# A change to a kernel

A Trainium2 kernel in Tile. Each change is traced through the code before it is run; then its result is given, and at the end why.

## The inputs

From the reference program:

~~~python
D_MODEL = 1024
BATCH = 1
SEQ = 256
DEPTH = 1
N_MEM = 256
EPS = 1e-6
GLA_HEADS = 4
GLA_DK = D_MODEL // 16
GLA_DV = D_MODEL // 8
GLA_RANK = 16
GLA_GATE_NORMALIZER = 16.0
GLA_CHUNK = 64
MOBA_HEADS = 4
MOBA_DH = D_MODEL // 16
MOBA_BLOCK = 256
MOBA_TOPK = 3
MOBA_QBLOCK = 128
MEM_HEADS = 4
MEM_DH = D_MODEL // 16
GLA_QK_W = GLA_HEADS * GLA_DK
GLA_V_W = GLA_HEADS * GLA_DV
MOBA_W = MOBA_HEADS * MOBA_DH
MEM_W = MEM_HEADS * MEM_DH
D_MIX = GLA_V_W + MOBA_W + MEM_W
IN_SPLITS = (GLA_QK_W, GLA_QK_W, GLA_V_W, GLA_V_W, GLA_RANK, MOBA_W, MOBA_W, MOBA_W, MEM_W)
D_IN = sum(IN_SPLITS)
N_GROUPS = 4
EXPERTS_PER_GROUP = 8
N_EXPERTS = N_GROUPS * EXPERTS_PER_GROUP
MOE_TOPK = 2
MOE_FF = D_MODEL // 2
MOE_BLOCK = 128
kernel_name = 'hymba_gla_moba_mem_hmoe_layer'
_drawn_inputs = setup_inputs
def setup_inputs(seed: int = 0) -> dict:
    key = jax.random.key(seed)
    ks = jax.random.split(key, 24)
    L = DEPTH
    def nrm(k, shape, fan_in):
        return jax.random.normal(k, shape, jnp.float32) * fan_in ** -0.5
    def gain(k, shape):
        return 1.0 + 0.02 * jax.random.normal(k, shape, jnp.float32)
    return {
        'x': jax.random.normal(ks[0], (BATCH, SEQ, D_MODEL), jnp.float32),
        'mem': jax.random.normal(ks[1], (BATCH, N_MEM, D_MODEL), jnp.float32),
        'attn_norm_g': gain(ks[2], (L, D_MODEL)),
        'mem_norm_g': gain(ks[3], (L, D_MODEL)),
        'w_in': nrm(ks[4], (L, D_MODEL, D_IN), D_MODEL),
        'w_gla_gk': nrm(ks[5], (L, GLA_RANK, GLA_QK_W), GLA_RANK),
        'b_gla_gk': 0.1 * jax.random.normal(ks[6], (L, GLA_QK_W), jnp.float32),
        'gla_out_norm_g': gain(ks[7], (L, GLA_DV)),
        'moba_q_norm_g': gain(ks[8], (L, MOBA_DH)),
        'moba_k_norm_g': gain(ks[9], (L, MOBA_DH)),
        'w_mem_kv': nrm(ks[10], (L, D_MODEL, 2 * MEM_W), D_MODEL),
        'mem_q_norm_g': gain(ks[11], (L, MEM_DH)),
        'mem_k_norm_g': gain(ks[12], (L, MEM_DH)),
        'w_out': nrm(ks[13], (L, D_MIX, D_MODEL), D_MIX),
        'ffn_norm_g': gain(ks[14], (L, D_MODEL)),
        'w_router_group': nrm(ks[15], (L, D_MODEL, N_GROUPS), D_MODEL),
        'b_router_group': 0.01 * jax.random.normal(ks[16], (L, N_GROUPS), jnp.float32),
        'w_router_expert': nrm(ks[17], (L, N_GROUPS, D_MODEL, EXPERTS_PER_GROUP), D_MODEL),
        'b_router_expert': 0.01 * jax.random.normal(ks[18], (L, N_GROUPS, EXPERTS_PER_GROUP), jnp.float32),
        'w_gate': nrm(ks[19], (L, N_EXPERTS, D_MODEL, MOE_FF), D_MODEL),
        'w_up': nrm(ks[20], (L, N_EXPERTS, D_MODEL, MOE_FF), D_MODEL),
        'w_down': nrm(ks[21], (L, N_EXPERTS, MOE_FF, D_MODEL), MOE_FF),
    }
def setup_inputs(seed=0):
    import zlib
    import numpy as np
    out = dict(_drawn_inputs(seed))
    spreads = {}
    factors = {'mem_norm_g': 8.0,
     'gla_out_norm_g': 25.131,
     'moba_q_norm_g': 29.929,
     'moba_k_norm_g': 29.432,
     'mem_q_norm_g': 8.0,
     'mem_k_norm_g': 8.0,
     'b_router_group': 62.178,
     'b_router_expert': 25.006,
     'b_gla_gk': 2.903,
     'ffn_norm_g': 8.0}
    for name, (base, spread) in spreads.items():
        noise = np.random.default_rng([zlib.crc32(name.encode()), seed]).standard_normal(out[name].shape)
        drawn = base * np.exp(spread * noise) if base else spread * noise
        out[name] = jnp.asarray(drawn.astype(out[name].dtype))
    for name, factor in factors.items():
        out[name] = (out[name] * factor).astype(out[name].dtype)
    return out
~~~

## The kernel

This version passes the check below. Parts that the changes do not touch are left out, as marked.

~~~python
from contextlib import ExitStack
import numpy as np
import concourse.bass as bass
import concourse.tile as tile
from concourse import mybir
from concourse.masks import make_identity
F32 = mybir.dt.float32
F32R = mybir.dt.float32r
BF16 = mybir.dt.bfloat16
I32 = mybir.dt.int32
U32 = mybir.dt.uint32
AF = mybir.ActivationFunctionType
# ... lines 13 to 15 left out
P = 128
T = 256
NT = T // P
D = 1024
KD = D // P
FF = 512
KF = FF // P
NE = 32
# ... lines 24 to 26 left out
NBLK = 16
EPS = 1e-6
BIG = 1e30
RING = 17
W4 = 4
LATE = 3
H4 = 4
SLOPES = [2.0 ** (-8.0 * (h + 1) / H4) for h in range(H4)]
def layer(tc, x, mem, attn_norm_g, mem_norm_g, w_in, w_gla_gk, b_gla_gk, gla_out_norm_g,
# ... lines 36 to 39 left out
    with ExitStack() as ctx:
        const = ctx.enter_context(tc.tile_pool(name="const", bufs=1))
        keep = ctx.enter_context(tc.tile_pool(name="keep", bufs=1))
        oh_pool = ctx.enter_context(tc.tile_pool(name="oh", bufs=2))
        ring = ctx.enter_context(tc.tile_pool(name="ring", bufs=RING))
        psum = ctx.enter_context(tc.tile_pool(name="psum", bufs=1, space=PSUM))
        fctx = ctx.enter_context(ExitStack())
        stage = fctx.enter_context(tc.tile_pool(name="stage", bufs=2))
        work = fctx.enter_context(tc.tile_pool(name="work", bufs=4))
        small = fctx.enter_context(tc.tile_pool(name="small", bufs=2))
        load = nc.sync.dma_start
        def bank(tag, name):
            return psum.tile([P, 512], F32, tag=tag, name=name, bufs=4 if tag == "mm" else 2)
        def slot(name, dtype=F32):
            return ring.tile([P, 2048], dtype, tag="chunk", name=name)
        def chunk(src, name, shape, v=None):
            v = slot(name) if v is None else v
            if len(shape) == 2:
                v = v.rearrange("p (a b) -> p a b", a=shape[0])
            else:
                v = v.rearrange("p (a b c) -> p a b c", a=shape[0], b=shape[1])
            load(out=v, in_=src)
            return v
        def load_rows(src, t, name):
# ... lines 64 to 73 stand in the diff
        nc.gpsimd.memset(mhalf, -0.5)
        hT = [slot(f"hT{n}", F32R).rearrange("p (a b) -> p a b", a=KD) for n in range(2)]
# ... lines 76 to 122 stand in the diff
        posm = keep.tile([P, NT, NE], F32, name="posm")
        gates = keep.tile([P, NT, NE], F32, name="gates")
        blk_pos = keep.tile([P, NT, NBLK], F32, name="blk_pos")
        blk_gate = keep.tile([P, NT, NBLK], F32, name="blk_gate")
        blk_e = keep.tile([P, NBLK], F32, name="blk_e")
        blk_n = keep.tile([P, 1], I32, name="blk_n")
        cur = keep.tile([P, 1], F32, name="cur")
        tot = keep.tile([P, NE], F32, name="tot")
        dec = keep.tile([P, 8], F32, name="dec")
        def batch_onehot(b):
            oh = oh_pool.tile([P, NT, EB, C], F32, name=f"oh{b}", tag="oh")
            nc.vector.tensor_tensor(oh, iota_s.unsqueeze(1).unsqueeze(1).to_broadcast([P, NT, EB, C]),
                                    posm[:, :, EB * b:EB * b + EB].unsqueeze(3).to_broadcast([P, NT, EB, C]),
                                    op=ALU.is_equal)
            return oh
        def rstd_of(ss, n, width, name):
            ms = small.tile([P, n], F32, name="ms_" + name, tag="ms")
            nc.vector.tensor_scalar(ms, ss, 1.0 / width, EPS, op0=ALU.mult, op1=ALU.add)
            r = small.tile([P, n], F32, name="rs_" + name, tag="rs")
            nc.gpsimd.tensor_tensor(r, ms, mhalf[:, 0:n], op=ALU.pow)
            return r
        def split(src, hi, lo):
            nc.scalar.copy(hi, src)
            nc.vector.tensor_tensor(lo, src, hi.bitcast(F32), op=ALU.subtract)
        PASSES = ((0, 0), (0, 1), (1, 0))
        def split_w(src, name):
            n = src.shape[1]
# ... lines 150 to 179 stand in the diff
            for _, k in pattern:
                n *= k
            ti = scr[:, 0:n]
            nc.gpsimd.iota(ti, pattern=pattern, base=base, channel_multiplier=cm)
            nc.gpsimd.tensor_copy(dst, ti)
            return dst
        iota_s = iota(const.tile([P, C], F32, name="iota_s"), [[1, C]], base=1)
        iota_b = iota(const.tile([P, P], F32, name="iota_b"), [[1, P]], base=1)
        iota_e = iota(const.tile([P, NE], F32, name="iota_e"), [[1, NE]])
        iota_g = iota(const.tile([P, NE], F32, name="iota_g"), [[1, 4], [0, 8]])
        amask = const.tile([P, P], I32, name="amask")
        nc.gpsimd.memset(amask, 1)
        nc.gpsimd.affine_select(out=amask, in_=amask, pattern=[[1, P]], base=0, channel_multiplier=-1,
                                compare_op=ALU.is_ge, fill=0)
        nc.gpsimd.memset(amask[0:64, 64:128], 0)
        ltri = const.tile([P, P], BF16, name="ltri")
        nc.gpsimd.memset(ltri, 1.0)
        nc.gpsimd.affine_select(out=ltri, in_=ltri, pattern=[[1, P]], base=-1, channel_multiplier=-1,
# ... lines 198 to 260 stand in the diff
            qn = work.tile([P, 512], F32, name="qn_" + name, tag="w2")[:, 0:64 * n]
            nc.scalar.activation(qn, ps, AF.Square)
            ss = small.tile([P, n], F32, name="ss_" + name, tag="ss")
            nc.vector.tensor_reduce(ss, qn.rearrange("p (a b) -> p a b", b=64), axis=AX.X, op=ALU.add)
            r = rstd_of(ss, n, 64, name)
            nc.vector.tensor_tensor(qn.rearrange("p (a b) -> p a b", b=64), ps.rearrange("p (a b) -> p a b", b=64),
                                    r.unsqueeze(2).to_broadcast([P, n, 64]), op=ALU.mult)
            return qn
        def heads_T(qns, n, g0, dst, name):
            for t, qn in enumerate(qns):
                pt = bank("tr", f"ptn_{name}{t}").rearrange("p (a b) -> p a b", a=4)
                for j in range(n // 2):
                    nc.tensor.transpose(pt[:, j], qn[:, P * j:P * j + P], ident)
                a = n // 4
                nc.vector.tensor_tensor(dst[:, :, P * t:P * t + P].rearrange("p (a b) c -> p a b c", a=a),
                                        pt[:, 0:n // 2].rearrange("p (a b) c -> p a b c", a=a),
                                        graw[:, g0:g0 + a].unsqueeze(2).unsqueeze(3).to_broadcast([P, a, 2, P]),
                                        op=ALU.mult)
# ... lines 279 to 330 stand in the diff
            pe = work.tile([P, 4, T], F32, name="pe_" + name, tag="w4", bufs=W4)
            if mask_t is not None:
                sm = pe
                rel = work.tile([P, T], F32, name=f"rel{t}", tag="w2")
                iota(rel, [[-1, T]], base=P * t, cm=1)
                nc.gpsimd.affine_select(out=rel, in_=rel, pattern=[[-1, T]], base=P * t, channel_multiplier=1,
                                        compare_op=ALU.is_ge, fill=BIG * 1e3)
                for h in range(H4):
                    nc.vector.scalar_tensor_tensor(sm[:, h, 0:n], rel[:, 0:n], -8.0 * SLOPES[h],
                                                   sc[h % 2][:, h // 2], op0=ALU.mult, op1=ALU.add)
                nc.vector.tensor_reduce(nm, sm[:, :, 0:n], axis=AX.X, op=ALU.max, negate=True)
                srcs = [sm[:, h, 0:n] for h in range(H4)]
            else:
                for par in range(2):
                    nc.vector.tensor_reduce(nm[:, par:4:2], sc[par], axis=AX.X, op=ALU.max, negate=True)
                srcs = [sc[h % 2][:, h // 2] for h in range(H4)]
            nc.vector.tensor_scalar(nm, nm, 0.125, None, op0=ALU.mult)
            for h in range(H4):
                nc.scalar.activation(pe[:, h, 0:n], srcs[h], AF.Exp, bias=nm[:, h:h + 1], scale=0.125,
                                     accum_out=den[:, h:h + 1])
            rd = small.tile([P, 4], F32, name="rd_" + name, tag="rd")
            nc.vector.reciprocal(rd, den)
            for h in range(H4):
                nc.vector.tensor_scalar(pe[:, h, 0:n], pe[:, h, 0:n], rd[:, h:h + 1], None, op0=ALU.mult)
            for jb in range(n // P):
                pt = bank("tr", f"ptp_{name}{jb}").rearrange("p (a b) -> p a b", a=4)
                for h in range(H4):
                    nc.tensor.transpose(pt[:, h], pe[:, h, P * jb:P * jb + P], ident)
                nc.scalar.copy(pT[:, jb, :, P * t:P * t + P], pt)
        def scores(qT, kT, t, n, name):
            ps = [bank("at", f"ps_{name}{par}").rearrange("p (a b) -> p a b", a=2)[:, :, 0:n] for par in range(2)]
            for pr in range(2):
                for par in range(2):
                    s = slice(64 * par, 64 * par + 64)
                    nc.tensor.matmul(ps[par][:, pr], qT[s, pr, P * t:P * t + P], kT[s, pr, 0:n], start=True, stop=True)
            return ps
        def pv(vals, pT, causal, k0, name):
            for pr in range(2):
                po = bank("at", f"po_{name}{pr}")[:, 0:T]
                for jb in range(NT):
                    j0 = P * jb if causal else 0
                    for par in range(2):
                        h = 2 * pr + par
                        d = slice(64 * par, 64 * par + 64)
                        nc.tensor.matmul(po[d, j0:T], vals[:, jb, 64 * h:64 * h + 64], pT[:, jb, h, j0:T],
                                         start=(jb == 0), stop=(jb == 1), skip_group_check=True)
                split(po, mix[1][:, 0, k0 + pr], mix[1][:, 1, k0 + pr])
        mbP = keep.tile([P, NT, H4, T], F32, name="mbP", tag="xn")
# ... lines 379 to 390 stand in the diff
            po = bank("mm", f"po_g{t}")
            for h in range(H4):
                nc.tensor.matmul(po[:, P * h:P * h + P], aT[h % 2][:, 2 * t + h // 2], vg[:, t, P * h:P * h + P],
                                 start=(h == 0), stop=False, skip_group_check=True)
            for pr in range(2):
                for cc in range(2):
                    c = 2 * t + cc
                    if c > 0:
                        nc.tensor.matmul(po[64 * cc:64 * cc + 64, 256 * pr:256 * pr + 256],
                                         qd[:, pr, 64 * c:64 * c + 64], st[c][:, pr], start=False, stop=True,
                                         skip_group_check=True)
            po_g.append(po)
        on = [sg1[:, 512 + 512 * t:1024 + 512 * t] for t in range(NT)]
        for t in range(NT):
            sq = work.tile([P, 512], F32, name=f"sq_g{t}", tag="w2")
            nc.scalar.activation(sq, po_g[t], AF.Square)
            ss = small.tile([P, 4], F32, name=f"ss_g{t}", tag="ss")
            nc.vector.tensor_reduce(ss, sq.rearrange("p (a b) -> p a b", b=P), axis=AX.X, op=ALU.add)
            r = rstd_of(ss, 4, P, f"g{t}")
# ... lines 410 to 416 stand in the diff
            softmax_T(scores(mqT, mkT, t, T, f"mm{t}"), T, None, mmP, t, f"mm{t}")
        for t, ps in enumerate(proj(w_r, hT, "p_r")):
            rs = work.tile([P, 512], F32, name=f"rs{t}", tag="w2")
            nc.scalar.activation(rs, ps, AF.Silu)
            nc.vector.tensor_tensor(on[t], on[t], rs, op=ALU.mult)
            pt = bank("tr", f"pt_g{t}").rearrange("p (a b) -> p a b", a=4)
            for h in range(H4):
                nc.tensor.transpose(pt[:, h], on[t][:, P * h:P * h + P], ident)
            tg = work.tile([P, 4, P], F32, name=f"tg_g{t}", tag="w2")
            nc.scalar.activation(tg, pt, AF.Copy, scale=gno)
# ... lines 427 to 433 stand in the diff
            wp = split_w(w_o[(k // 2 + 2) % 4][:, k % 2:k % 2 + 1], name)
            for t in ts:
                for half in range(2):
                    for n, (a, b) in enumerate(PASSES):
                        nc.tensor.matmul(po[t][half], mix[k // 4][:, a, k % 4, P * t:P * t + P],
                                         wp[b][:, 0, 512 * half:512 * half + 512],
# ... lines 440 to 456 stand in the diff
            xT = stage.tile([P, KD, P], F32, name=f"xT{t}", tag="hi")
# ... lines 458 to 470 stand in the diff
            return v.to_broadcast([P, NT, n])
        iota_e2, iota_g2 = (v.unsqueeze(1).to_broadcast([P, NT, NE]) for v in (iota_e, iota_g))
        gm = sm_tile([P, NT, 8], "gm")
        gi = sm_tile([P, NT, 8], "gi", U32)
        for t in range(NT):
            nc.vector.max(gm[:, t], lg[:, t, 0:8])
            nc.vector.max_index(gi[:, t], gm[:, t], lg[:, t, 0:8])
# ... lines 478 to 482 left out
        nc.vector.scalar_tensor_tensor(le, pen, -BIG, lg[:, :, 8:40], op0=ALU.mult, op1=ALU.add)
# ... lines 484 to 495 left out
        nc.vector.tensor_tensor(sel, s0, s1, op=ALU.add)
        pp = bank("at", "pp")
        nc.tensor.matmul(pp[:, 0:32], ltri, sel[:, 0], start=True, stop=True)
        nc.tensor.matmul(pp[:, 32:64], ones, sel[:, 0], start=True, stop=False)
        nc.tensor.matmul(pp[:, 32:64], ltri, sel[:, 1], start=False, stop=True)
        nc.vector.scalar_tensor_tensor(posm, pp[:, 0:64].rearrange("p (a b) -> p a b", a=NT), 1.0, sel,
# ... lines 502 to 508 stand in the diff
        den = sm_tile([P, NT], "dng")
        ex4 = sm_tile([P, NT, 4], "ex4")
        exl = sm_tile([P, NT, NE], "exl")
        for t in range(NT):
            nc.scalar.activation(ex4[:, t], lg[:, t, 0:4], AF.Exp, bias=ng[:, t, 0:1], accum_out=den[:, t:t + 1])
            nc.scalar.activation(exl[:, t], le[:, t], AF.Exp, bias=ng[:, t, 1:2])
        nc.vector.tensor_tensor(exl, exl, sel, op=ALU.mult)
        den2 = sm_tile([P, NT], "den2")
        nc.vector.tensor_reduce(den2, exl, axis=AX.X, op=ALU.add)
        nc.vector.tensor_tensor(den2, den2, den, op=ALU.mult)
        nc.vector.reciprocal(den, den2)
        nc.vector.tensor_tensor(gates, exl, wide(den.unsqueeze(2), NE), op=ALU.mult)
        pt = bank("at", "ptot")
        nc.tensor.matmul(pt[:, 0:32], ones, sel[:, 0], start=True, stop=False)
# ... lines 523 to 530 stand in the diff
        def gather(oh, name):
            xg = ex.tile([P, KD, P], F32, name="xg_" + name, tag="xg", bufs=1)
            pgs = [bank("tr", f"pg_{name}{q}").rearrange("p (a b) -> p a b", a=4) for q in range(2)]
            for t in range(NT):
                for q in range(2):
                    for j in range(4):
                        nc.tensor.matmul(pgs[q][:, j], xn[:, t, 4 * q + j], oh[:, t], start=(t == 0 and j == 0),
                                         stop=(t == NT - 1), skip_group_check=True)
            for q in range(2):
                nc.vector.tensor_tensor(xg[:, 4 * q:4 * q + 4], pgs[q],
                                        g_ffn[:, 4 * q:4 * q + 4].unsqueeze(2).to_broadcast([P, 4, P]), op=ALU.mult)
            return xg
        def swiglu_T(pg, pu, name):
            sg = ex.tile([P, FF], F32, name="sg_" + name, tag="sg", bufs=1)
            nc.scalar.activation(sg, pg, AF.Silu)
            nc.vector.tensor_tensor(sg, sg, pu, op=ALU.mult)
            ph = bank("tr", "ph_" + name).rearrange("p (a b) -> p a b", a=4)
# ... lines 548 to 552 left out
        def spread(ohg, name):
            ps = bank("tr", "pst_" + name)[:, 0:T]
# ... lines 555 to 559 left out
        def combine(sT, pdn, name, cols):
# ... lines 561 to 563 left out
            for t in range(NT):
                pc = bank("at", f"pc_{name}{t}{cols}")[:, 0:n]
# ... lines 566 to 576 left out
        tiles = {}
# ... lines 578 to 600 left out
        def batch(b, final=False):
# ... lines 602 to 631 left out
            else:
                prefetch(len(loads))
                for c in range(8):
# ... lines 635 to 643 left out
                    if c in (3, 5, 6, 7):
                        c0 = {3: 0, 5: 4}.get(c, c) * P
# ... lines 646 to 648 left out
        def overflow_blocks():
# ... lines 650 to 662 left out
            shp = [P, NBLK, NE]
# ... lines 664 to 688 left out
        def overflow():
            nblk = nc.values_load(blk_n[0:1, 0:1], min_val=0, max_val=NBLK)
            with tc.For_i(0, nblk, 1):
# ... lines 692 to 715 left out
                for i in range(KD):
                    for w, ps in ((w_gate, pg), (w_up, pu)):
                        wt = ex.tile([P, 1, FF], F32, name="ovw", tag="y", bufs=2)
                        src = w[0, bass.ds(e, 1)].rearrange("e (p i) f -> p e i f", i=KD)
# ... lines 720 to 723 left out
                for i in range(KF):
                    for half in range(2):
                        wt = ex.tile([P, 1, FF], F32, name="ovw", tag="y", bufs=2)
                        src = w_down[0, bass.ds(e, 1)].rearrange("e (i p) n -> p e i n", p=P)
# ... lines 728 to 742 left out
def kernel(**inputs):
# ... lines 744 to 747 left out
    for name in _INS:
        a = np.ascontiguousarray(inputs[name])
        arrays[f"in_{name}_dram"] = a
        args.append(nc.dram_tensor(f"in_{name}_dram", a.shape, mybir.dt.from_np(a.dtype), kind="ExternalInput").ap())
    args.append(nc.dram_tensor("out_0_dram", (1, T, D), F32, kind="ExternalOutput").ap())
# ... lines 753 to 756 left out
~~~

## The check

Each version is built for the chip and then run in the instruction-level simulator with its race detector on. The run must end, and the outputs must be finite and agree with the reference within bounds. A version can fail by a data race, a semaphore race, a deadlock, NaN or inf, wrong values, a read of memory that it has not written, or a refusal by the build. The simulator fills memory that was never written with NaN and refuses most reads of bytes that still belong to an earlier tile. Tile gives a tile its slot at its first write; tiles of one tag take their slots in the order in which the code first writes them, while other ready work may be reordered; a deadlock over slots is found when the kernel is built.

## Change 1, to the kernel above

~~~diff
--- before.py
+++ after.py
@@ -64,10 +64,6 @@
             r = work.tile([P, D], F32, name=name, tag="w4", bufs=W4)
             load(out=r, in_=src[0, P * t:P * t + P])
             return r
-        def load_p8(src, name):
-            t = const.tile([P, KD], F32, name=name)
-            load(out=t, in_=src[0].rearrange("(p i) -> p i", i=KD))
-            return t
         ident = const.tile([P, P], F32, name="ident")
         make_identity(nc, ident)
         mhalf = const.tile([P, 8], F32, name="mhalf")
@@ -76,47 +72,57 @@
         memT = [slot(f"memT{n}", F32R).rearrange("p (a b) -> p a b", a=KD) for n in range(2)]
         sg0, sg1, sh0, sh1 = slot("sg0"), slot("sg1"), slot("sh0"), slot("sh1")
         mix = [slot(f"mix{n}", F32R).rearrange("p (a b c) -> p a b c", a=2, b=4) for n in range(2)]
-        nc.vector.memset(sg0, 0.0)
-        nc.vector.memset(sg1, 0.0)
-        for s in (sh0, sh1):
+        for s in (sg0, sg1, sh0, sh1):
             nc.gpsimd.memset(s[:, 0:1], 0.0)
         for s in [m[:, 0, 0, 0:2] for m in mix] + [m[:, 0, 0:2] for m in hT + memT]:
             nc.gpsimd.memset(s.bitcast(F32), 0.0)
-        win = w_in[0].rearrange("(p i) e -> p i e", i=KD)
+        win = w_in[0].rearrange("(i p) e -> p i e", p=P)
+        def win_half(src, c0, name, h):
+            return chunk(src[:, 4 * h:4 * h + 4, c0:c0 + 512], f"{name}{h}", (4, 512))
         def win_chunk(src, c0, name):
-            return [chunk(src[:, 4 * h:4 * h + 4, c0:c0 + 512], f"{name}{h}", (4, 512)) for h in range(2)]
+            return [win_half(src, c0, name, h) for h in range(2)]
+        def load_gain(g, name):
+            t = work.tile([P, D], F32, name=name, tag="gain", bufs=1)
+            load(out=t, in_=g[0:1, :].broadcast_to([P, D]))
+            return t
         x2 = keep.tile([P, NT, D], F32, name="x2")
-        for t in range(NT):
-            load(out=x2[:, t], in_=x[0, P * t:P * t + P])
-        g_attn = load_p8(attn_norm_g, "g_attn")
+        load(out=x2[:, 0], in_=x[0, 0:P])
+        g_attn = load_gain(attn_norm_g, "g_attn")
+        load(out=x2[:, 1], in_=x[0, P:T])
+        w_mb = win_chunk(win, 1552, "w_mb")
         wlr = const.tile([P, KD, 16], F32, name="wlr")
         load(out=wlr, in_=win[:, :, 1536:1552])
-        w_qk = win_chunk(win, 0, "w_qk")
+        w_qk = [win_half(win, 0, "w_qk", 0)]
+        mems = [load_rows(mem, 0, "mem0")]
+        w_qk.append(win_half(win, 0, "w_qk", 1))
         wgk = work.tile([16, 256], F32, name="wgk", tag="w2")
         load(out=wgk, in_=w_gla_gk[0])
         bgk = const.tile([P, 2], F32, name="bgk")
         load(out=bgk, in_=b_gla_gk[0].rearrange("(n p) -> p n", p=P))
+        mems.append(load_rows(mem, 1, "mem1"))
+        g_mem = load_gain(mem_norm_g, "g_mem")
         graw = const.tile([P, 4], F32, name="graw")
         for c, g in enumerate((moba_q_norm_g, moba_k_norm_g, mem_q_norm_g, mem_k_norm_g)):
             for half in range(2):
-                load(out=graw[64 * half:64 * half + 64, c:c + 1], in_=g[0].rearrange("(p o) -> p o", o=1))
-        w_mb = win_chunk(win, 1552, "w_mb")
-        g_mem = load_p8(mem_norm_g, "g_mem")
+                nc.gpsimd.dma_start(out=graw[64 * half:64 * half + 64, c:c + 1], in_=g[0].rearrange("(p o) -> p o", o=1))
         w_v = win_chunk(win, 512, "w_v")
-        g_ffn = load_p8(ffn_norm_g, "g_ffn")
         gno = const.tile([P, 1], F32, name="gno")
         load(out=gno, in_=gla_out_norm_g[0].rearrange("(p o) -> p o", o=1))
+        g_ffn = const.tile([P, KD], F32, name="g_ffn")
+        load(out=g_ffn, in_=ffn_norm_g[0].rearrange("(p i) -> p i", i=KD))
+        w_kv = win_chunk(w_mem_kv[0].rearrange("(i p) e -> p i e", p=P), 0, "w_kv")
         wr = const.tile([P, KD, 40], F32, name="wr")
         nc.gpsimd.memset(wr[:, :, 4:8], 0.0)
-        load(out=wr[:, :, 0:4], in_=w_router_group[0].rearrange("(p i) g -> p i g", i=KD))
+        load(out=wr[:, :, 0:4], in_=w_router_group[0].rearrange("(i p) g -> p i g", p=P))
         for g in range(4):
-            load(out=wr[:, :, 8 + 8 * g:16 + 8 * g], in_=w_router_expert[0, g].rearrange("(p i) e -> p i e", i=KD))
+            load(out=wr[:, :, 8 + 8 * g:16 + 8 * g], in_=w_router_expert[0, g].rearrange("(i p) e -> p i e", p=P))
         br = const.tile([P, 40], F32, name="br")
         nc.gpsimd.memset(br[:, 4:8], -BIG)
         load(out=br[:, 0:4], in_=b_router_group[0:1, :].broadcast_to([P, 4]))
         load(out=br[:, 8:40], in_=b_router_expert.rearrange("l g e -> l (g e)").broadcast_to([P, 32]))
+        gfn = const.tile([P, KD], F32, name="gfn")
+        load(out=gfn, in_=ffn_norm_g[0].rearrange("(i p) -> p i", p=P))
         w_e = win_chunk(win, 2064, "w_e")
-        w_kv = win_chunk(w_mem_kv[0].rearrange("(p i) e -> p i e", i=KD), 0, "w_kv")
         w_r = win_chunk(win, 1024, "w_r")
         w_o = [chunk(w_out[0, 256 * c:256 * c + 256].rearrange("(k p) n -> p k n", p=P), f"w_o{c}", (2, D))
                for c in (2, 3, 0, 1)]
@@ -150,30 +156,23 @@
             parts = [stage.tile([P, n, 1024 // n], F32R, name=f"{name}_{k}", tag=k) for k in ("hi", "lo")]
             split(src, *parts)
             return parts
-        def norm(src, name):
+        def norm(src, g, name):
             junk = work.tile([P, D], BF16, name="junk_" + name, tag="w2")
             ss = small.tile([P, 1], F32, name="ss_" + name, tag="ss")
             nc.scalar.activation(junk, src, AF.Square, accum_out=ss)
             r = rstd_of(ss, 1, D, name)
-            xh = work.tile([P, KD, P], F32, name="xh_" + name, tag="w4", bufs=W4)
-            nc.vector.tensor_scalar(xh, src.rearrange("p (q i) -> p i q", i=KD), r, None, op0=ALU.mult)
+            xh = work.tile([P, D], F32, name="xh_" + name, tag="w4", bufs=W4)
+            nc.vector.scalar_tensor_tensor(xh, src, r, g, op0=ALU.mult, op1=ALU.mult)
             return xh
-        def norm_T(xh, t, g, dst, name):
+        def norm_T(xh, t, dst, name):
             for q in range(2):
                 pt = bank("tr", f"pt_{name}{q}").rearrange("p (a b) -> p a b", a=4)
                 for j in range(4):
-                    nc.tensor.transpose(pt[:, j], xh[:, 4 * q + j], ident)
-                tg = work.tile([P, 4, P], F32, name=f"tg_{name}{q}", tag="w2")
-                nc.vector.tensor_tensor(tg, pt, g[:, 4 * q:4 * q + 4].unsqueeze(2).to_broadcast([P, 4, P]), op=ALU.mult)
-                split(tg, *(d[:, 4 * q:4 * q + 4, P * t:P * t + P] for d in dst))
-        cmask = const.tile([P, 8, 64], BF16, name="cmask")
-        nc.vector.memset(cmask, 1.0)
-        nc.vector.memset(cmask[:, :, 0:1], 0.0)
-        wl = work.tile([P, KD, P], F32, name="wl", tag="w4", bufs=W4)
-        nc.vector.memset(wl, 0.0)
-        xhs = [norm(x2[:, t], f"x{t}") for t in range(NT)]
-        for t in range(NT):
-            norm_T(xhs[t], t, g_attn, hT, f"x{t}")
+                    nc.tensor.transpose(pt[:, j], xh[:, 512 * q + P * j:512 * q + P * j + P], ident)
+                split(pt, *(d[:, 4 * q:4 * q + 4, P * t:P * t + P] for d in dst))
+        xhs = [norm(x2[:, t], g_attn, f"x{t}") for t in range(NT)]
+        for t in range(NT):
+            norm_T(xhs[t], t, hT, f"x{t}")
         scr = const.tile([P, T], I32, name="scr")
         def iota(dst, pattern, base=0, cm=0):
             n = 1
@@ -198,63 +197,15 @@
                                 compare_op=ALU.is_ge, fill=0.0)
         ones = const.tile([P, P], BF16, name="ones")
         nc.gpsimd.memset(ones, 1.0)
-        pqk = [bank("mm", f"pqk{n}").rearrange("p (a b) -> p a b", a=2) for n in range(2)]
-        for pc in range(4):
-            wp = split_w(w_qk[pc // 2][:, 2 * (pc % 2):2 * (pc % 2) + 2], f"wqk{pc}")
-            for ii in range(2):
-                i = 2 * pc + ii
-                for m in range(4):
-                    for n, (a, b) in enumerate(PASSES):
-                        nc.tensor.matmul(pqk[m // 2][:, m % 2], wp[b][:, ii, P * m:P * m + P], hT[a][:, i],
-                                         start=(i == 0 and n == 0 and m % 2 == 0), stop=(i == KD - 1 and n == 2),
-                                         skip_group_check=True)
-        nc.vector.tensor_copy(wl[:, :, 0:16], wlr)
-        wl2 = split_w(wl, "wl")
-        plr = bank("at", "plr")[:, 0:T]
-        for i in range(KD):
-            for n, (a, b) in enumerate(PASSES):
-                nc.tensor.matmul(plr, wl2[b][:, i], hT[a][:, i], start=(i == 0 and n == 0),
-                                 stop=(i == KD - 1 and n == 2))
-        lrT = work.tile([16, T], F32, name="lrT", tag="w2")
-        nc.scalar.copy(lrT, plr[0:16])
-        pz = bank("at", "pz").rearrange("p (a b) -> p a b", a=2)
-        for pr in range(2):
-            nc.tensor.matmul(pz[:, pr], wgk[:, P * pr:P * pr + P], lrT, start=True, stop=True)
-        pq, pk = pqk
-        shp = sh0.rearrange("p (n a b) -> p n a b", n=4, a=2)
-        zabs, gl = shp[:, 0], shp[:, 1]
-        for pr in range(2):
-            nc.scalar.activation(zabs[:, pr], pz[:, pr], AF.Abs, bias=bgk[:, pr:pr + 1])
-            nc.vector.tensor_scalar(gl[:, pr], pz[:, pr], bgk[:, pr:pr + 1], 0.0, op0=ALU.add, op1=ALU.min)
-        nc.scalar.activation(zabs, zabs, AF.Exp, scale=-1.0)
-        nc.scalar.activation(zabs, zabs, AF.Ln, bias=1.0)
-        nc.vector.tensor_tensor(gl, gl, zabs, op=ALU.subtract)
-        cumf, leftf = shp[:, 2], shp[:, 3]
-        cum = cumf.rearrange("p a (c b) -> p (a c) b", b=64)
-        left = leftf.rearrange("p a (c b) -> p (a c) b", b=64)
-        nc.vector.tensor_tensor_scan(cumf.rearrange("p a b -> p (a b)"), cmask.rearrange("p a b -> p (a b)"),
-                                     gl.rearrange("p a b -> p (a b)"), 0.0, op0=ALU.mult, op1=ALU.add)
-        e1 = work.tile([P, 2, T], F32, name="e1", tag="w2")
-        nc.scalar.activation(e1, cumf, AF.Exp, scale=1.0 / 16)
-        nc.vector.tensor_copy(dec, e1.rearrange("p a (c b) -> p (a c) b", b=64)[:, :, 63])
-        e2, e3 = zabs, gl
-        nc.scalar.activation(e2, cumf, AF.Exp, scale=-1.0 / 16)
-        nc.vector.tensor_tensor(left, cum[:, :, 63:64].to_broadcast([P, 8, 64]), cum, op=ALU.subtract)
-        nc.scalar.activation(e3, leftf, AF.Exp, scale=1.0 / 16)
-        qd, ki, ke = [
-            sg0[:, 512 * n:512 * n + 512].rearrange("p (a b) -> p a b", a=2) for n in range(3)]
-        nc.vector.scalar_tensor_tensor(qd, pq, 0.125, e1, op0=ALU.mult, op1=ALU.mult)
-        nc.vector.tensor_tensor(ki, pk, e2, op=ALU.mult)
-        nc.vector.tensor_tensor(ke, pk, e3, op=ALU.mult)
         def proj(wc, src, name):
             ps = [bank("mm", f"{name}{t}") for t in range(NT)]
-            for pc in range(4):
-                wp = split_w(wc[pc // 2][:, 2 * (pc % 2):2 * (pc % 2) + 2], f"{name}w{pc}")
-                for ii in range(2):
-                    i = 2 * pc + ii
-                    for t in range(NT):
+            for h in range(2):
+                wps = [split_w(wc[h][:, 2 * c:2 * c + 2], f"{name}w{h}{c}") for c in range(2)]
+                for t in range(NT):
+                    for ii in range(4):
+                        i = 4 * h + ii
                         for n, (a, b) in enumerate(PASSES):
-                            nc.tensor.matmul(ps[t], src[a][:, i, P * t:P * t + P], wp[b][:, ii],
+                            nc.tensor.matmul(ps[t], src[a][:, i, P * t:P * t + P], wps[ii // 2][b][:, ii % 2],
                                              start=(i == 0 and n == 0), stop=(i == KD - 1 and n == 2))
             return ps
         def head_norm(ps, n, name):
@@ -279,52 +230,71 @@
         mbT = sh1[:, 0:1024].rearrange("p (a b) -> p a b", a=4)
         vg = sh1[:, 1024:2048].rearrange("p (a b) -> p a b", a=NT)
         mbn = [head_norm(ps, 8, f"mb{t}") for t, ps in enumerate(proj(w_mb, hT, "p_mb"))]
-        for t in range(NT):
-            norm_T(norm(load_rows(mem, t, f"mem{t}"), f"m{t}"), t, g_mem, memT, f"m{t}")
-        for t, ps in enumerate(proj(w_v, hT, "p_v")):
-            nc.scalar.copy(vg[:, t], ps)
+        wl = [work.tile([P, KD, 16], F32R, name=f"wl{n}", tag="w2") for n in range(2)]
+        split(wlr, *wl)
+        plr = bank("at", "plr")[:, 0:32].rearrange("p (a b) -> p a b", a=NT)
+        for t in range(NT):
+            for i in range(KD):
+                for n, (a, b) in enumerate(PASSES):
+                    nc.tensor.matmul(plr[:, t], hT[a][:, i, P * t:P * t + P], wl[b][:, i],
+                                     start=(t == 0 and i == 0 and n == 0), stop=(i == KD - 1 and n == 2),
+                                     skip_group_check=True)
+        lr = small.tile([P, NT, 16], F32, name="lr", bufs=1)
+        nc.scalar.copy(lr, plr)
+        ptl = bank("tr", "pt_lr")[0:16, 0:T]
+        for t in range(NT):
+            nc.tensor.transpose(ptl[:, P * t:P * t + P], lr[:, t], ident)
+        lrT = work.tile([16, T], F32, name="lrT", tag="w2")
+        nc.scalar.copy(lrT, ptl)
+        pz = bank("at", "pz").rearrange("p (a b) -> p a b", a=2)
+        for pr in range(2):
+            nc.tensor.matmul(pz[:, pr], wgk[:, P * pr:P * pr + P], lrT, start=True, stop=True)
+        cmask = work.tile([P, 8, 64], BF16, name="cmask", tag="w2")
+        nc.gpsimd.memset(cmask, 1.0)
+        nc.gpsimd.memset(cmask[:, :, 0:1], 0.0)
+        shp = sh0.rearrange("p (n a b) -> p n a b", n=4, a=2)
+        zabs, gl = shp[:, 0], shp[:, 1]
+        for pr in range(2):
+            nc.scalar.activation(zabs[:, pr], pz[:, pr], AF.Abs, bias=bgk[:, pr:pr + 1])
+            nc.vector.tensor_scalar(gl[:, pr], pz[:, pr], bgk[:, pr:pr + 1], 0.0, op0=ALU.add, op1=ALU.min)
+        nc.scalar.activation(zabs, zabs, AF.Exp, scale=-1.0)
+        nc.scalar.activation(zabs, zabs, AF.Ln, bias=1.0)
+        nc.vector.tensor_tensor(gl, gl, zabs, op=ALU.subtract)
+        cumf, leftf = shp[:, 2], shp[:, 3]
+        cum = cumf.rearrange("p a (c b) -> p (a c) b", b=64)
+        left = leftf.rearrange("p a (c b) -> p (a c) b", b=64)
+        nc.vector.tensor_tensor_scan(cumf.rearrange("p a b -> p (a b)"), cmask.rearrange("p a b -> p (a b)"),
+                                     gl.rearrange("p a b -> p (a b)"), 0.0, op0=ALU.mult, op1=ALU.add)
+        e1 = work.tile([P, 2, T], F32, name="e1", tag="w2")
+        nc.scalar.activation(e1, cumf, AF.Exp, scale=1.0 / 16)
+        nc.vector.tensor_copy(dec, e1.rearrange("p a (c b) -> p (a c) b", b=64)[:, :, 63])
+        e2, e3 = zabs, gl
+        nc.scalar.activation(e2, cumf, AF.Exp, scale=-1.0 / 16)
+        nc.vector.tensor_tensor(left, cum[:, :, 63:64].to_broadcast([P, 8, 64]), cum, op=ALU.subtract)
+        nc.scalar.activation(e3, leftf, AF.Exp, scale=1.0 / 16)
+        pqk = [bank("mm", f"pqk{n}").rearrange("p (a b) -> p a b", a=2) for n in range(2)]
+        for pc in range(4):
+            wp = split_w(w_qk[pc // 2][:, 2 * (pc % 2):2 * (pc % 2) + 2], f"wqk{pc}")
+            for ii in range(2):
+                i = 2 * pc + ii
+                for m in range(4):
+                    for n, (a, b) in enumerate(PASSES):
+                        nc.tensor.matmul(pqk[m // 2][:, m % 2], wp[b][:, ii, P * m:P * m + P], hT[a][:, i],
+                                         start=(i == 0 and n == 0 and m % 2 == 0), stop=(i == KD - 1 and n == 2),
+                                         skip_group_check=True)
+        pq, pk = pqk
+        qd, ki, ke = [
+            sg0[:, 512 * n:512 * n + 512].rearrange("p (a b) -> p a b", a=2) for n in range(3)]
+        nc.vector.scalar_tensor_tensor(qd, pq, 0.125, e1, op0=ALU.mult, op1=ALU.mult)
+        nc.vector.tensor_tensor(ki, pk, e2, op=ALU.mult)
+        nc.vector.tensor_tensor(ke, pk, e3, op=ALU.mult)
+        zero = nc.gpsimd.memset
+        zero(sg0[:, 1536:2048], 0.0)
+        for c in range(4):
+            zero(sg1[:, 512 * c:512 * c + 512], 0.0)
+        for t in range(NT):
+            norm_T(norm(mems[t], g_mem, f"m{t}"), t, memT, f"m{t}")
         heads_T(mbn, 8, 0, mbT, "mb")
-        ken = left.rearrange("p a b -> p (a b)").rearrange("p (a b c) -> p a b c", a=NT, b=2)
-        pt = bank("tr", "pt_ke").rearrange("p (a b) -> p a b", a=4)
-        for t in range(NT):
-            for pr in range(2):
-                nc.tensor.transpose(pt[:, 2 * t + pr], ke[:, pr, P * t:P * t + P], ident)
-        nc.scalar.copy(ken.rearrange("p a b c -> p (a b) c"), pt)
-        aT = [s.rearrange("p (a b) -> p a b", a=4) for s in (sg0[:, 1536:2048], sg1[:, 0:512])]
-        pa = [bank("at", f"pa{par}").rearrange("p (a b) -> p a b", a=4) for par in range(2)]
-        for t in range(NT):
-            for pr in range(2):
-                for par in range(2):
-                    s = slice(64 * par, 64 * par + 64)
-                    nc.tensor.matmul(pa[par][:, 2 * t + pr], ki[s, pr, P * t:P * t + P], qd[s, pr, P * t:P * t + P],
-                                     start=True, stop=True)
-        for par in range(2):
-            nc.vector.copy_predicated(aT[par], amask.unsqueeze(1).to_broadcast([P, 4, P]), pa[par])
-        st = [None] + [sg1[:, 512 * c:512 * c + 512].rearrange("p (a b) -> p a b", a=2) for c in (1, 2, 3)]
-        pd = [bank("mm", f"pd{c}").rearrange("p (a b) -> p a b", a=2) for c in range(3)]
-        for cs in ((0, 1), (2,)):
-            for pr in range(2):
-                for c in cs:
-                    s = slice(64 * (c % 2), 64 * (c % 2) + 64)
-                    nc.tensor.matmul(pd[c][:, pr], ken[s, c // 2, pr], vg[s, c // 2, 256 * pr:256 * pr + 256],
-                                     start=True, stop=True)
-        for c in range(3):
-            for pr in range(2):
-                for par in range(2):
-                    d = slice(64 * par, 64 * par + 64)
-                    f = slice(P * par, P * par + P)
-                    if c == 0:
-                        nc.vector.tensor_copy(st[1][d, pr, f], pd[c][d, pr, f])
-                    else:
-                        nc.vector.scalar_tensor_tensor(
-                            st[c + 1][d, pr, f], st[c][d, pr, f], dec[d, 4 * pr + c:4 * pr + c + 1],
-                            pd[c][d, pr, f], op0=ALU.mult, op1=ALU.add)
-        vb = zabs.rearrange("p a b -> p (a b)").rearrange("p (a b) -> p a b", a=NT)
-        mqT = gl
-        mqn = []
-        for t, ps in enumerate(proj(w_e, hT, "p_e")):
-            nc.scalar.copy(vb[:, t], ps[:, 0:256])
-            mqn.append(head_norm(ps[:, 256:512], 4, f"mq{t}"))
         def softmax_T(sc, n, mask_t, pT, t, name):
             nm = small.tile([P, 4], F32, name="nm_" + name, tag="nm")
             den = small.tile([P, 4], F32, name="den_" + name, tag="den")
@@ -379,12 +349,56 @@
         for t in range(NT):
             n = P * (t + 1)
             softmax_T(scores(mbT[:, 0:2], mbT[:, 2:4], t, n, f"mb{t}"), n, t, mbP, t, f"mb{t}")
+        for t, ps in enumerate(proj(w_v, hT, "p_v")):
+            nc.scalar.copy(vg[:, t], ps)
+        ken = left.rearrange("p a b -> p (a b)").rearrange("p (a b c) -> p a b c", a=NT, b=2)
+        pt = bank("tr", "pt_ke").rearrange("p (a b) -> p a b", a=4)
+        for t in range(NT):
+            for pr in range(2):
+                nc.tensor.transpose(pt[:, 2 * t + pr], ke[:, pr, P * t:P * t + P], ident)
+        nc.scalar.copy(ken.rearrange("p a b c -> p (a b) c"), pt)
+        aT = [s.rearrange("p (a b) -> p a b", a=4) for s in (sg0[:, 1536:2048], sg1[:, 0:512])]
+        pa = [bank("at", f"pa{par}").rearrange("p (a b) -> p a b", a=4) for par in range(2)]
+        for t in range(NT):
+            for pr in range(2):
+                for par in range(2):
+                    s = slice(64 * par, 64 * par + 64)
+                    nc.tensor.matmul(pa[par][:, 2 * t + pr], ki[s, pr, P * t:P * t + P], qd[s, pr, P * t:P * t + P],
+                                     start=True, stop=True)
+        for par in range(2):
+            nc.vector.copy_predicated(aT[par], amask.unsqueeze(1).to_broadcast([P, 4, P]), pa[par])
+        st = [None] + [sg1[:, 512 * c:512 * c + 512].rearrange("p (a b) -> p a b", a=2) for c in (1, 2, 3)]
+        pd = [bank("mm", f"pd{c}").rearrange("p (a b) -> p a b", a=2) for c in range(3)]
+        for cs in ((0, 1), (2,)):
+            for pr in range(2):
+                for c in cs:
+                    s = slice(64 * (c % 2), 64 * (c % 2) + 64)
+                    nc.tensor.matmul(pd[c][:, pr], ken[s, c // 2, pr], vg[s, c // 2, 256 * pr:256 * pr + 256],
+                                     start=True, stop=True)
+        for c in range(3):
+            for pr in range(2):
+                for par in range(2):
+                    d = slice(64 * par, 64 * par + 64)
+                    f = slice(P * par, P * par + P)
+                    if c == 0:
+                        nc.vector.tensor_copy(st[1][d, pr, f], pd[c][d, pr, f])
+                    else:
+                        nc.vector.scalar_tensor_tensor(
+                            st[c + 1][d, pr, f], st[c][d, pr, f], dec[d, 4 * pr + c:4 * pr + c + 1],
+                            pd[c][d, pr, f], op0=ALU.mult, op1=ALU.add)
         mkT = cumf
         mv = ken.rearrange("p a b c -> p a (b c)")
         mkn = []
         for t, ps in enumerate(proj(w_kv, memT, "p_kv")):
             nc.scalar.copy(mv[:, t], ps[:, 256:512])
             mkn.append(head_norm(ps[:, 0:256], 4, f"mk{t}"))
+        heads_T(mkn, 4, 3, mkT, "mk")
+        vb = zabs.rearrange("p a b -> p (a b)").rearrange("p (a b) -> p a b", a=NT)
+        mqT = gl
+        mqn = []
+        for t, ps in enumerate(proj(w_e, hT, "p_e")):
+            nc.scalar.copy(vb[:, t], ps[:, 0:256])
+            mqn.append(head_norm(ps[:, 256:512], 4, f"mq{t}"))
         heads_T(mqn, 4, 2, mqT, "mq")
         po_g = []
         for t in range(NT):
@@ -410,7 +424,6 @@
             nc.vector.tensor_tensor(on[t].rearrange("p (a b) -> p a b", b=P),
                                     po_g[t].rearrange("p (a b) -> p a b", b=P),
                                     r.unsqueeze(2).to_broadcast([P, 4, P]), op=ALU.mult)
-        heads_T(mkn, 4, 3, mkT, "mk")
         pv(vb, mbP, True, 0, "mb")
         mmP = keep.tile([P, NT, H4, T], F32, name="mmP", tag="xn")
         for t in range(NT):
@@ -427,7 +440,7 @@
             split(tg, *(mix[0][:, n, :, P * t:P * t + P] for n in range(2)))
         pv(mv, mmP, False, 2, "mm")
         xn = keep.tile([P, NT, KD, P], F32, name="xn", tag="xn")
-        nc.vector.tensor_tensor(wr, wr, g_ffn.unsqueeze(2).to_broadcast([P, KD, 40]), op=ALU.mult)
+        nc.vector.tensor_tensor(wr, wr, gfn.unsqueeze(2).to_broadcast([P, KD, 40]), op=ALU.mult)
         lg = small.tile([P, NT, 40], F32, name="lg", bufs=1)
         po = [[bank("mm", f"p_o{t}{half}") for half in range(2)] for t in range(NT)]
         def out_proj(k, ts, name):
@@ -440,17 +453,14 @@
                                          start=(k == 4 and n == 0), stop=(k == 3 and n == 2))
         for k in (4, 5, 6, 7, 0, 1, 2, 3):
             out_proj(k, range(NT), f"wo{k}")
-        xps, rss = [], []
-        for t in range(NT):
-            xp = work.tile([P, KD, P], F32, name=f"xp{t}", tag="w4", bufs=W4)
+        rss = []
+        for t in range(NT):
             ssh = small.tile([P, 2], F32, name=f"ssh{t}", tag="ssh")
             for half in range(2):
-                c = slice(512 * half, 512 * half + 512)
-                dst = xp[:, :, 64 * half:64 * half + 64]
-                nc.vector.tensor_tensor(dst, po[t][half].rearrange("p (q i) -> p i q", i=KD),
-                                        x2[:, t, c].rearrange("p (q i) -> p i q", i=KD), op=ALU.add)
-                junk = work.tile([P, KD, 64], F32, name=f"junk2_{t}{half}", tag="w2")
-                nc.scalar.activation(junk, dst, AF.Square, accum_out=ssh[:, half:half + 1])
+                xs = x2[:, t, 512 * half:512 * half + 512]
+                nc.vector.tensor_tensor(xs, xs, po[t][half], op=ALU.add)
+                junk = work.tile([P, 512], F32, name=f"junk2_{t}{half}", tag="w2")
+                nc.scalar.activation(junk, xs, AF.Square, accum_out=ssh[:, half:half + 1])
             ss = small.tile([P, 1], F32, name=f"ss2_{t}", tag="ss")
             nc.vector.tensor_tensor(ss, ssh[:, 0:1], ssh[:, 1:2], op=ALU.add)
             rss.append(rstd_of(ss, 1, D, f"f{t}"))
@@ -458,13 +468,12 @@
             for q in range(2):
                 pt = bank("tr", f"pt_f{t}{q}").rearrange("p (a b) -> p a b", a=4)
                 for j in range(4):
-                    nc.tensor.transpose(pt[:, j], xp[:, 4 * q + j], ident)
+                    nc.tensor.transpose(pt[:, j], x2[:, t, 512 * q + P * j:512 * q + P * j + P], ident)
                 (nc.vector.tensor_copy, nc.scalar.copy)[q](xT[:, 4 * q:4 * q + 4], pt)
             pl = bank("at", f"pl{t}")[:, 0:40]
             for i in range(KD):
                 nc.tensor.matmul(pl, xT[:, i], wr[:, i], start=(i == 0), stop=(i == KD - 1))
             nc.vector.scalar_tensor_tensor(lg[:, t], pl, rss[t], br, op0=ALU.mult, op1=ALU.add)
-            xps.append(xp)
         def sm_tile(shape, name, dtype=F32):
             return small.tile(shape, dtype, name=name, bufs=1)
         def wide(v, n):
@@ -502,7 +511,7 @@
                                        op0=ALU.add, op1=ALU.mult)
         oh0 = batch_onehot(0)
         for t in range(NT):
-            nc.scalar.activation(xn[:, t], xps[t], AF.Copy, scale=rss[t])
+            nc.scalar.activation(xn[:, t], x2[:, t].rearrange("p (q i) -> p i q", i=KD), AF.Copy, scale=rss[t])
         ng = sm_tile([P, NT, 2], "ng")
         nc.vector.tensor_scalar(ng[:, :, 0:1], gm[:, :, 0:1], -1.0, None, op0=ALU.mult)
         nc.vector.tensor_scalar(ng[:, :, 1:2], em[:, :, 0:1], -1.0, None, op0=ALU.mult)
@@ -523,8 +532,6 @@
         nc.tensor.matmul(pt[:, 0:32], ones, sel[:, 1], start=False, stop=True)
         nc.vector.tensor_copy(tot, pt[:, 0:32])
         nc.vector.memset(cur, 0.0)
-        for t in range(NT):
-            nc.gpsimd.tensor_copy(x2[:, t].rearrange("p (q i) -> p i q", i=KD), xps[t])
         fctx.close()
         late = ctx.enter_context(tc.tile_pool(name="late", bufs=LATE))
         ex = ctx.enter_context(tc.tile_pool(name="ex", bufs=2))
~~~

### Trace

1. The hunks, in order.
- `load_p8` removed.
- Loads: full zeroing of `sg0`/`sg1` becomes a one-column memset; `win`, `w_kv`, `wr` go to `(i p)` layout; new tag "gain" ([P, D] fp32, bufs=1) for `g_attn` and `g_mem`; new `gfn`; `mems` loaded early on tag "w4"; `graw` moves to `nc.gpsimd.dma_start`; ring order becomes w_mb, w_qk, w_v, w_kv, w_e, w_r, w_o.
- `norm` takes the gain; `norm_T` calls `split(pt, ...)` directly on a "tr" bank; the old `wl` and `tg` are gone.
- The qk/gate block is moved down; `proj` keeps two `split_w` results live (tags "hi", "lo").
- New `wl` pair on "w2", `plr` with N=16 in an "at" bank, `lr`, `ptl`, `cmask` on "w2", late zeroing of `sg0[:, 1536:2048]` and `sg1`.
- GLA block after the mb softmax; `p_kv` before `p_e`; `heads_T(mkn...)` moved up, in two hunks.
- `wr` is scaled by `gfn`; the residual is added in place in `x2`; `xp`, `xps` and the final GpSimd copy are removed; `xn` reads `x2` with a strided pattern.

2. Layouts. `xh[:, 512*q + P*j : ...]` transposed gives `hT[p, i]` = feature 128i+p with i = 4q+j. `win`, `w_kv`, `wr`, `gfn` and `xT` all use `(i p)`, so they agree. `xn` uses `"p (q i) -> p i q"`, feature 8q+i, which matches `g_ffn` `(p i)` and the printed `w_gate` pattern `"e (p i) f"`. `x2` after the in-place add holds what the removed copy used to put there. No mismatch.

3. Zeroing. `zero(sg0[:, 1536:2048])` and four 512-column memsets of `sg1` precede `copy_predicated` into `aT` and the `st` writes. `qd`, `ki`, `ke` cover `sg0[:, 0:1536]` fully. Every byte later read has a writer.

4. Tag "w4", four slots. First writes in code order: mem0, mem1, xh_x0, xh_x1, xh_m0, xh_m1, pe. xh_m0 takes a slot freed by xh_x0 after its transposes; xh_m1 takes xh_x1's or mem0's. Four live at most, so this closes.

5. Tag "gain", one slot. `g_mem` waits until `xh_x1` has read `g_attn`. That needs `x2`, `g_attn` and a "w4" slot, all from loads written before `g_mem`. No cycle.

6. `proj` holds two "hi" and two "lo" tiles; `stage` has `bufs=2`. For h=1 the splits wait for the h=0 matmuls, which are earlier in code. It fits exactly.

7. Tag "w2", four slots (`work` has `bufs=4`). First writes in code order: wgk (load), junk_x0, junk_x1, qn_mb0, qn_mb1, wl0, wl1, lrT, cmask, e1. Do four slots suffice?
- junk_x0 and junk_x1 are freed at once.
- `wgk` is last read by `nc.tensor.matmul(pz[:, pr], wgk[...], lrT, ...)`.
- `mbn` (qn_mb0, qn_mb1) is last read in `heads_T(mbn, 8, 0, mbT, "mb")`, far later in code.
- So wgk, qn_mb0, qn_mb1 hold three slots when `split(wlr, *wl)` runs. `nc.scalar.copy(hi, src)` gives wl0 the fourth.
- `nc.vector.tensor_tensor(lo, src, hi...)` needs a fifth for wl1. wl0 is held until the `plr` matmuls, which read wl1 in pass (0, 1). wgk is held until `pz`, which needs lrT, lr, plr and so wl1. Neither can free first.
- Only a qn slot can free, through `heads_T(mbn)`.

8. Can `heads_T(mbn)` run ahead of wl1? Its data needs are qn, `ident`, `graw` and `sh1`; none depends on wl1. Its first instruction writes `pt = bank("tr", f"ptn_{name}{t}")`, a new tile of tag "tr". Tiles of one tag are first written in code order. The "tr" tiles in code order: pt_x00, pt_x01, pt_x10, pt_x11, `pt_lr`, pt_m00 to pt_m11, then ptn_mb0 and ptn_mb1. So ptn_mb0 comes after `pt_lr`.
- `pt_lr` is first written by `nc.tensor.transpose(ptl[...], lr[:, t], ident)`, which reads `lr`.
- `lr` comes from `nc.scalar.copy(lr, plr)`, and `plr` needs `wl[1]`.
- The pt_m tiles add a second path: they need `norm(mems[t])`, whose junk_m tiles are "w2" tiles later than wl1.
The cycle is closed: wl1 needs a "w2" slot; the slot needs qn_mb0 released; that needs ptn_mb0 written; that follows pt_lr; that needs wl1. In the passing code `wgk` was already freed by `pz` before `mbn` existed, and `wl2` lived on "hi"/"lo". This slot deadlock does not depend on the schedule.

9. Ring, `RING = 17`. Eight slots are claimed by the small memsets plus hT, memT: hT 2, memT 2, sg/sh 4, mix 2 make 10. Seven remain: w_mb0, w_mb1, w_qk0, w_qk1, w_v0, w_v1, w_kv0. w_kv1 waits on w_mb0, which `p_mb` frees without needing later loads. No separate cycle appears here.

10. Space. "gain" adds 4096 bytes a partition, `gfn` and `lr` about 160; `cmask` (1024 bytes) leaves `const`. The total cannot be formed from the printed lines, so a space refusal is possible but not shown.

11. `split(pt, ...)`: ScalarE reads the bank, then VectorE reads it with `hi` as its SBUF input. VectorE depends on `hi`, so the two reads are ordered, and there is one PSUM input only. The Trainium skill, "PSUM — Partial Sum Buffer", allows one PSUM tensor input per VectorE instruction. The same holds for `tensor_tensor(xs, xs, po[t][half])`.

12. `plr`: `start` only at t=0, i=0, n=0 clears the bits of the bank on all four quadrants (M=128). Group t=1 writes columns 16 to 31 with clear bits and overwrites, then adds. That page names this idiom for disjoint columns. Whether an F32R matmul with 16 moving columns meets a builder check, the Trainium skill does not say.

13. `graw` from the GpSimd queue is a plain fp32 copy of 64 partitions, legal on that queue; `heads_T` reads it after the DMA through the tile dependency.

14. Weighing. Layouts, zeroing, "w4", "gain", "hi"/"lo" and the ring close. The "w2"/"tr" cycle of steps 7 and 8 is certain given code-order first writes, and a deadlock over slots is found at build. A space refusal or a check on the narrow F32R matmul is only possible. The forecast is a deadlock at `split(wlr, *wl)`, with wl1 never given a slot.

Verdict before the run: it deadlocks (chance of passing: 9 in 100).

### Result

The version deadlocked.

~~~text
DeadlockException: Deadlock detected!
Tile wl1_343 (needed by I-345, InstTensorTensor from kernel.py::152) is waiting for a slot of tag 'w2' of pool 'work' (bufs=4); all of that tag's slots are held by qn_mb0_324, qn_mb1_333, wgk_123, wl0_342.
Tile p_kvw10_hi_824 (needed by I-826, InstTensorCopy from kernel.py::151) is waiting for a slot of tag 'hi' of pool 'stage' (bufs=2); all of that tag's slots are held by p_kvw00_hi_792, p_kvw01_hi_796.
Tile w_o0_177 (needed by I-178, InstDMACopy from kernel.py::61) is waiting for a slot of tag 'chunk' of pool 'ring' (bufs=17); all of that tag's slots are held by hT0_86, hT1_87, memT0_88, memT1_89, mix0_94, mix1_95, sg0_90, sg1_91, sh0_92, sh1_93, w_e0_165, w_e1_167, w_kv1_150, w_o2_173, w_o3_175, w_r0_169, w_r1_171.
If the tiles on a line above must be live at the same time, raise bufs= for their tag or give some of them another tag.
  line 760, in kernel: with tile.TileContext(nc) as tc:
~~~

## Trying a fix

Steps 7 and 8 found it. On the message's first line, `wl1_343` lacks a "w2" slot: `wgk_123`, `qn_mb0_324`, `qn_mb1_333` and `wl0_342` hold all four. The "hi" and "chunk" lines are later waits behind it. Tags "hi" and "lo" can take the pair.

~~~diff
--- before.py
+++ after.py
@@ -231,5 +231,5 @@
         vg = sh1[:, 1024:2048].rearrange("p (a b) -> p a b", a=NT)
         mbn = [head_norm(ps, 8, f"mb{t}") for t, ps in enumerate(proj(w_mb, hT, "p_mb"))]
-        wl = [work.tile([P, KD, 16], F32R, name=f"wl{n}", tag="w2") for n in range(2)]
+        wl = [stage.tile([P, KD, 16], F32R, name=f"wl_{k}", tag=k) for k in ("hi", "lo")]
         split(wlr, *wl)
         plr = bank("at", "plr")[:, 0:32].rearrange("p (a b) -> p a b", a=NT)
~~~

The `p_mb` matmuls free "hi" and "lo" without needing `wl`, and `plr` then frees the pair for the `wqk` splits. On "w2", `lrT` joins `wgk` and the two qn tiles; `pz` frees two slots for `cmask` and `e1`, and `junk_m0` follows `cmask`. No bytes are added, since the tags hold larger tiles. Still open are the change's 4096 bytes of "gain" and faults hidden by the deadlock; a pass is likelier than not. Chance of passing: 80 in 100.

The patched version passed the check.

The pass bears out the count: with the pair off "w2" the build orders the kernel, the later waits vanish and no hidden fault shows; the patched version was not run on a chip. The patch cures the fault and keeps the change apart from the tag of the pair. Until `plr` ends, the pair holds one of the two "hi" slots and one of the two "lo" slots. Moving `wgk` off "w2" would also fit by that tag's slot count.

## Why change 1 failed

A tile's slot comes free only after its last access, here that of its last reader. When that reader must first write a tile of another tag, code order within that tag can place it behind the work that waits for the slot. If no other slot of the waiting tag can come free either, no order of the instructions helps. The first-write order is the stated check's, the live count the code's.

On a chip. The build stops while the instructions are being ordered, so no program exists and nothing reaches a chip.

The trace in hindsight. The forecast was right, and steps 7 and 8 decided it. Step 9 is false in "Eight slots are claimed by the small memsets plus hT, memT": the memsets claim ten with hT and memT, six without; its total of 10 and seven remaining hold. The patched version settles the risks of steps 10 and 12: it keeps "gain", `gfn`, `lr` and the 16-column F32R `plr` matmul, and it changes no tag's largest tile, so the space suffices and the build accepts the matmul.

To carry over. When a block is moved, or new tiles are put on a shared tag, between the producer and the late reader of that tag's tiles, count the live tiles of that tag at each new first write against `bufs`. Check whether the reader that would free a slot writes a tile of another tag that code order places behind the waiting work.
